# A change to a kernel

A Trainium2 kernel in Tile. Each change is traced through the code before it is run; then its result is given, and at the end why.

## The reference

~~~python
import math
import jax, jax.numpy as jnp
from jax import lax
import numpy as np
D_MODEL = 1024
BATCH = 1
SEQ = 1024
DEPTH = 1
MLSTM_HEADS = 4
MLSTM_HEAD_DIM = 256
MLSTM_WIDTH = MLSTM_HEADS * MLSTM_HEAD_DIM
CONV_WIDTH = 4
CHUNK = 64
POOL_WINDOWS = (2, 4, 8, 16)
POOL_GROUPS = len(POOL_WINDOWS)
POOL_GROUP_DIM = 128
POOL_WIDTH = POOL_GROUPS * POOL_GROUP_DIM
N_BRANCHES = 2
D_FF = int(math.ceil((8 * D_MODEL / 3) / 256) * 256)
EPS = 1e-6
SPLIT_SIZES = (2 * MLSTM_WIDTH, MLSTM_WIDTH, MLSTM_WIDTH, MLSTM_HEADS, MLSTM_HEADS, POOL_WIDTH, N_BRANCHES * D_MODEL)
N_IN = sum(SPLIT_SIZES)
kernel_name = "hybrid_mlstm_pool_gated_block"
def rms_norm(x, g):
    xf = x.astype(jnp.float32)
    y = xf * lax.rsqrt(jnp.mean(xf * xf, axis=-1, keepdims=True) + EPS)
    return (y * g.astype(jnp.float32)).astype(x.dtype)
def causal_depthwise_conv(u, w):
    c = u.shape[-1]
    return lax.conv_general_dilated(
        u, w[:, None, :].astype(u.dtype), window_strides=(1,), padding=[(CONV_WIDTH - 1, 0)],
        dimension_numbers=("NWC", "WIO", "NWC"), feature_group_count=c)
def mlstm_chunkwise(q, k, v, log_i, log_f):
    b_, s_, h_, dh = q.shape
    nc = s_ // CHUNK
    def to_chunks(t):
        return t.reshape(b_, nc, CHUNK, h_, -1).transpose(1, 0, 3, 2, 4)
    def gate_chunks(t):
        return t.reshape(b_, nc, CHUNK, h_).transpose(1, 0, 3, 2)
    causal = jnp.tril(jnp.ones((CHUNK, CHUNK), dtype=bool))
    def step(carry, xs):
        c_state, n_state, m_prev = carry
        qc, kc, vc, li, lf = xs
        bcum = jnp.cumsum(lf, axis=-1)
        dmat = jnp.where(causal, bcum[..., :, None] - bcum[..., None, :] + li[..., None, :], -jnp.inf)
        inter = bcum + m_prev[..., None]
        m = jnp.maximum(inter, jnp.max(dmat, axis=-1))
        dexp = jnp.exp(dmat - m[..., None])
        w_inter = jnp.exp(inter - m)
        s = jnp.einsum('bhld,bhsd->bhls', qc, kc) * dexp
        num = w_inter[..., None] * jnp.einsum('bhvk,bhlk->bhlv', c_state, qc) + jnp.einsum('bhls,bhsv->bhlv', s, vc)
        den = w_inter * jnp.einsum('bhk,bhlk->bhl', n_state, qc) + jnp.sum(s, axis=-1)
        h = num / jnp.maximum(jnp.abs(den), jnp.exp(-m))[..., None]
        b_last = bcum[..., -1]
        g = b_last[..., None] - bcum + li
        m_new = jnp.maximum(b_last + m_prev, jnp.max(g, axis=-1))
        w = jnp.exp(g - m_new[..., None])
        decay = jnp.exp(b_last + m_prev - m_new)
        c_state = decay[..., None, None] * c_state + jnp.einsum('bhsv,bhsk->bhvk', vc * w[..., None], kc)
        n_state = decay[..., None] * n_state + jnp.einsum('bhs,bhsk->bhk', w, kc)
        return (c_state, n_state, m_new), h
    init = (jnp.zeros((b_, h_, dh, dh), jnp.float32), jnp.zeros((b_, h_, dh), jnp.float32),
            jnp.zeros((b_, h_), jnp.float32))
    xs = (to_chunks(q), to_chunks(k), to_chunks(v), gate_chunks(log_i), gate_chunks(log_f))
    _, h = lax.scan(step, init, xs)
    return h.transpose(1, 0, 3, 2, 4).reshape(b_, s_, h_, dh)
def pool_mixer(p, w_pool, pool_scale):
    b_, s_, _ = p.shape
    pg = p.reshape(b_, s_, POOL_GROUPS, POOL_GROUP_DIM).astype(jnp.float32)
    cs = jnp.cumsum(pg, axis=1)
    t = jnp.arange(s_)
    outs = []
    for gi, w in enumerate(POOL_WINDOWS):
        csg = cs[:, :, gi]
        shifted = jnp.pad(csg, ((0, 0), (w, 0), (0, 0)))[:, :s_]
        cnt = jnp.minimum(t + 1, w).astype(jnp.float32)[None, :, None]
        outs.append((csg - shifted) / cnt - pg[:, :, gi])
    pooled = jnp.stack(outs, axis=2).astype(p.dtype)
    y = jnp.einsum('bsgc,gcd->bsgd', pooled, w_pool).reshape(b_, s_, POOL_WIDTH)
    return y * pool_scale
def setup_inputs(seed: int = 0) -> dict:
    key = jax.random.key(seed)
    ks = jax.random.split(key, 20)
    nrm = lambda k, shape, scale: jax.random.normal(k, shape, jnp.float32) * scale
    return {
        "x": nrm(ks[0], (BATCH, SEQ, D_MODEL), 1.0),
        "norm1_g": 1.0 + nrm(ks[1], (DEPTH, D_MODEL), 0.02),
        "w_in": nrm(ks[2], (DEPTH, D_MODEL, N_IN), D_MODEL ** -0.5),
        "conv_qk": nrm(ks[3], (DEPTH, CONV_WIDTH, 2 * MLSTM_WIDTH), CONV_WIDTH ** -0.5),
        "b_igate": nrm(ks[4], (DEPTH, MLSTM_HEADS), 0.1),
        "b_fgate": jnp.tile(jnp.linspace(3.0, 6.0, MLSTM_HEADS, dtype=jnp.float32)[None], (DEPTH, 1))
                   + nrm(ks[5], (DEPTH, MLSTM_HEADS), 0.1),
        "mh_norm_g": 1.0 + nrm(ks[6], (DEPTH, MLSTM_WIDTH), 0.02),
        "w_pool": nrm(ks[7], (DEPTH, POOL_GROUPS, POOL_GROUP_DIM, POOL_GROUP_DIM), POOL_GROUP_DIM ** -0.5),
        "pool_scale": 1.0 + nrm(ks[8], (DEPTH, POOL_WIDTH), 0.1),
        "w_branch_a": nrm(ks[9], (DEPTH, MLSTM_WIDTH, D_MODEL), MLSTM_WIDTH ** -0.5),
        "w_branch_b": nrm(ks[10], (DEPTH, POOL_WIDTH, D_MODEL), POOL_WIDTH ** -0.5),
        "b_gate": nrm(ks[11], (DEPTH, N_BRANCHES * D_MODEL), 0.01),
        "w_out": nrm(ks[12], (DEPTH, D_MODEL, D_MODEL), D_MODEL ** -0.5),
        "norm2_g": 1.0 + nrm(ks[13], (DEPTH, D_MODEL), 0.02),
        "w_ffn_gate": nrm(ks[14], (DEPTH, D_MODEL, D_FF), D_MODEL ** -0.5),
        "w_ffn_up": nrm(ks[15], (DEPTH, D_MODEL, D_FF), D_MODEL ** -0.5),
        "w_ffn_down": nrm(ks[16], (DEPTH, D_FF, D_MODEL), D_FF ** -0.5),
        "final_norm_g": 1.0 + nrm(ks[17], (D_MODEL,), 0.02),
    }
def reference(x, norm1_g, w_in, conv_qk, b_igate, b_fgate, mh_norm_g, w_pool, pool_scale,
              w_branch_a, w_branch_b, b_gate, w_out, norm2_g, w_ffn_gate, w_ffn_up, w_ffn_down,
              final_norm_g):
    b_, s_, _ = x.shape
    split_idx = list(np.cumsum(SPLIT_SIZES)[:-1])
    for l in range(DEPTH):
        h = rms_norm(x, norm1_g[l])
        z = h @ w_in[l]
        qk_pre, v, o_pre, i_pre, f_pre, pool_in, gate_pre = jnp.split(z, split_idx, axis=-1)
        qk = jax.nn.silu(causal_depthwise_conv(qk_pre, conv_qk[l]))
        q, k = jnp.split(qk, 2, axis=-1)
        heads = lambda t: t.reshape(b_, s_, MLSTM_HEADS, MLSTM_HEAD_DIM).astype(jnp.float32)
        qh = heads(q) * (MLSTM_HEAD_DIM ** -0.5)
        kh, vh = heads(k), heads(v)
        log_i = (i_pre + b_igate[l]).astype(jnp.float32)
        log_f = jax.nn.log_sigmoid((f_pre + b_fgate[l]).astype(jnp.float32))
        hm = mlstm_chunkwise(qh, kh, vh, log_i, log_f)
        hm = hm * lax.rsqrt(jnp.mean(hm * hm, axis=-1, keepdims=True) + EPS)
        hm = hm.reshape(b_, s_, MLSTM_WIDTH).astype(x.dtype) * mh_norm_g[l]
        y_a = (jax.nn.sigmoid(o_pre) * hm) @ w_branch_a[l]
        y_b = pool_mixer(pool_in, w_pool[l], pool_scale[l]) @ w_branch_b[l]
        g_a, g_b = jnp.split(jax.nn.sigmoid(gate_pre + b_gate[l]), N_BRANCHES, axis=-1)
        x = x + (g_a * y_a + g_b * y_b) @ w_out[l]
        h2 = rms_norm(x, norm2_g[l])
        x = x + (jax.nn.silu(h2 @ w_ffn_gate[l]) * (h2 @ w_ffn_up[l])) @ w_ffn_down[l]
    return rms_norm(x, final_norm_g)
_drawn_inputs = setup_inputs
def setup_inputs(seed=0):
    import zlib
    import numpy as np
    out = dict(_drawn_inputs(seed))
    spreads = {}
    factors = {'norm1_g': 3.864,
     'b_igate': 64.0,
     'mh_norm_g': 8.0,
     'b_gate': 21.437,
     'norm2_g': 4.108,
     'final_norm_g': 8.251}
    for name, (base, spread) in spreads.items():
        noise = np.random.default_rng([zlib.crc32(name.encode()), seed]).standard_normal(out[name].shape)
        drawn = base * np.exp(spread * noise) if base else spread * noise
        out[name] = __import__('jax').numpy.asarray(drawn.astype(out[name].dtype))
    for name, factor in factors.items():
        out[name] = (out[name] * factor).astype(out[name].dtype)
    return out
~~~

## The kernel

This version passes the check below. Parts that the changes do not touch are left out, as marked.

~~~python
# ... lines 1 to 4 stand in the diff
from concourse._compat import with_exitstack
F32 = mybir.dt.float32
F32R = mybir.dt.float32r
AF = mybir.ActivationFunctionType
ALU = mybir.AluOpType
P = 128
S = 1024
D = 1024
KT = D // P
KH = KT // 2
NT = S // P
NC = NT // 2
H = 4
DH = 256
CW = 4
WINDOWS = (2, 4, 8, 16)
PADW = 16
DFF = 2816
NFF = DFF // P
EPS = 1e-6
BANKS = {"mm": 6, "aux": 2}
EVZ = {"o": 4, "x": 4}
# ... lines 27 to 32 stand in the diff
A_END = 188
Z_Q, Z_K, Z_V, Z_O, Z_P, Z_GA, Z_GB = 0, 8, 16, 24, 32, 36, 44
Z_END = 52
ORDER = (
    (Z_V, 1), (Z_O, 0), (Z_Q, 0), (Z_O, 1), (Z_K, 0), (Z_V, 2), (Z_Q, 1), (Z_O, 2), (Z_K, 1), (Z_V, 3), (Z_Q, 2), (Z_O, 3),
    (Z_K, 2), (Z_GA, 0), (Z_Q, 3), (Z_GA, 1), (Z_K, 3), (Z_GA, 2), (Z_P, 0), (Z_GA, 3), (Z_P, 1), (Z_GB, 0), (Z_GB, 1),
# ... lines 39 to 45 stand in the diff
    const = pool(ctx, "const", 1)
    rawp = pool(ctx, "rawp", 4)
    psp = ctx.enter_context(tc.tile_pool(name="psp", bufs=6, space=bass.MemoryType.PSUM))
    dram = ctx.enter_context(tc.tile_pool(name="dram", bufs=1, space=bass.MemoryType.DRAM))
    cst = const.tile([P, C_END], F32, name="cst")
    par = const.tile([P, A_END], F32, name="par")
    nc.sync.dma_start(out=par, in_=params)
    ident = cst[:, C_ID:C_ID + P]
    tri = cst[:, C_TRI:C_TRI + P]
    ones = cst[:, C_ONE:C_ONE + P]
    nhalf = const.tile([P, NT], F32, name="nhalf")
    nc.gpsimd.memset(nhalf, -0.5)
    rsb = const.tile([P, S], F32, name="rsb")
    rs1 = const.tile([P, NT], F32, name="rs1")
    enm = const.tile([P, NT, H], F32, name="enm")
    cd = const.tile([P, 3, NT, H], F32, name="cd")
    e_get = const.tile([P, NT, H], F32, name="e_get")
    e_put = const.tile([P, NT, H], F32, name="e_put")
    e_keep = const.tile([P, NC, H], F32, name="e_keep")
    z_d = dram.tile([Z_END, P, S], F32, name="z_d")
    x2_d = dram.tile([KT, P, S], F32, name="x2_d")
    g_d = dram.tile([NFF, P, S], F32, name="g_d")
    r_d = dram.tile([H, S], F32, name="r_d")
    yb_d = dram.tile([KT, P, S], F32, name="yb_d")
    m_d = dram.tile([H, NT + 1], F32, name="m_d")
    def col(base, j):
        return par[:, base + j:base + j + 1]
    def halves(t):
        return [t[:, 0:512], t[:, 512:1024]]
    def bank(tag="mm"):
# ... lines 76 to 86 stand in the diff
        n = src.shape[-1]
        split(hi[:, :n], lo[:, :n], src)
        return hi, lo
# ... lines 90 to 96 stand in the diff
            l = [w[:, w0 + k * P:w0 + (k + 1) * P] for w in wt]
            r = [act(k, half) for half in range(2)]
            for a, b in ((0, 0), (0, 1), (1, 0)):
                for half in range(2):
                    nc.tensor.matmul(
                        ps[half], lhsT=l[a], rhs=r[half][b],
                        start=(k == 0 and (a, b) == (0, 0)), stop=(k == nk - 1 and a == 1),
                    )
        return ps
# ... lines 106 to 147 stand in the diff
                l = [a[:, i, kp * P:(kp + 1) * P] for i in range(2)]
                r = [T[b][kp][:, i, :] for i in range(2)]
                mm3(ps, l, r, start and kp == 0, kp == KH - 1, True)
        A, B, C = bank(), bank(), bank()
        product(A, ws[0], "b11", True)
        nc.scalar.copy(out=o1[0], in_=A)
        product(C, ws[1], "d1", True)
        nc.scalar.copy(out=o2[1], in_=C)
        product(A, ws[2], "d2", False)
        nc.scalar.copy(out=o1[1], in_=A)
        product(B, ws[3], "b21", True)
        nc.vector.tensor_add(out=o1[0], in0=B, in1=o1[0])
        product(A, ws[4], "d3", False)
        nc.vector.tensor_add(out=o2[1], in0=A, in1=o2[1])
        product(C, ws[5], "b22", False)
# ... lines 163 to 181 stand in the diff
        nc.vector.tensor_scalar(out=ms, in0=ss, scalar1=1.0 / D, scalar2=EPS, op0=ALU.mult, op1=ALU.add)
# ... lines 183 to 189 stand in the diff
            nc.scalar.copy(out=dst[:, i * 512:(i + 1) * 512], in_=ps)
    def token_sums(sq, n):
        ps = bank("aux")
        for t in range(n):
            nc.tensor.matmul(ps[:, t:t + 1], lhsT=sq[:, t * P:(t + 1) * P], rhs=ones[:, 0:1], start=True, stop=True)
        return ps[:, 0:n]
    with ExitStack() as c1:
        tp = pool(c1, "tz", 1)
        sp = pool(c1, "sz", 12, "right")
        sfp = pool(c1, "sfz", 1, "right")
        ev = pool(c1, "evz", 1, "right")
        sm = pool(c1, "smz", 1, "right")
        def etile(tag="e"):
            return ev.tile([P, SLOT], F32, tag=tag, name=tag, bufs=EVZ[tag])
        T = {b: [tp.tile([P, 2, 512], F32R, name=f"z{b}{k}") for k in range(KH)] for b in reversed(OPS)}
        wif = sp.tile([P, KT, P], F32R, tag="s", name="wif")
        nc.vector.memset(wif.bitcast(F32), 0.0)
        w8 = par[:, A_IF:A_IF + 8 * KT].rearrange("p (k e) -> p k e", e=8)
        operand_if = wif[:, :, 0:8], wif[:, :, 8:16]
        split(*operand_if, w8)
        xg, b12, wt = {}, [], []
        gps = [bank() for _ in range(2)]
        pss = [[bank() for _ in range(2)] for _ in range(2)]
        for kp in range(KH):
            for i in range(2):
                k = kp + i * KH
                t = etile("ox"[i])[:, :S]
                nc.sync.dma_start(out=t, in_=xt[k])
                if i == 0:
                    nc.vector.tensor_scalar_mul(out=t, in0=t, scalar1=col(A_N1, k))
                else:
                    nc.scalar.activation(out=t, in_=t, func=AF.Copy, scale=col(A_N1, k))
                xg[k] = t
# ... lines 223 to 229 stand in the diff
                k = kp + i * KH
                act = ((T["b11"], b12), (T["b21"], T["b22"]))[i]
                for half in range(2):
                    r = [act[half][kp][:, a, :] for a in range(2)]
                    for a in range(2):
                        nc.tensor.matmul(gps[half], lhsT=wif[:, k, :], rhs=r[a], start=k == 0 and a == 0, stop=k == KT - 1 and a == 1)
                    for f in range(2):
# ... lines 237 to 243 stand in the diff
            nc.scalar.copy(out=halves(grow)[half], in_=gps[half][0:16, :])
        o = [etile("o"), etile("o")]
        for f in range(2):
            for half in range(2):
                nc.scalar.copy(out=o[f][:, half * 512:(half + 1) * 512], in_=pss[f][half])
            nc.scalar.dma_start(out=z_d[Z_V + f], in_=o[f][:, :S])
        ss = sm.tile([P, NT], F32, name="ss1")
        for t in range(NT):
            r = etile("x")[:, :S]
            nc.sync.dma_start(out=r, in_=x[t * P:(t + 1) * P, :])
            nc.scalar.activation(out=r, in_=r, func=AF.Square, accum_out=ss[:, t:t + 1])
        inverse_rms(sm, ss, rs1)
        along_rows(rsb, rs1, etile("x"), NT)
        rsb2 = halves(rsb)
        ps = bank("aux")
        gps = ps[:, 0:NT * 16].rearrange("p (t e) -> p t e", e=16)
        for t in range(NT):
            nc.tensor.transpose(out=gps[:, t, :], in_=grow[:, t * P:(t + 1) * P], identity=cst[0:16, C_ID:C_ID + 16])
        gsb = sm.tile([P, NT, 8], F32, name="gsb")
        nc.scalar.copy(out=gsb, in_=gps[:, :, 0:8])
        nc.vector.tensor_add(out=gsb, in0=gps[:, :, 8:16], in1=gsb)
        def gates():
            for t in range(NT):
                nc.vector.tensor_scalar_mul(out=gsb[:, t, :], in0=gsb[:, t, :], scalar1=rs1[:, t:t + 1])
            fb = sm.tile([P, NT, H], F32, name="fb")
            li = sm.tile([P, NT, H], F32, name="li")
            for hh in range(H):
                nc.vector.tensor_scalar(out=li[:, :, hh], in0=gsb[:, :, hh], scalar1=col(A_BIF, hh), scalar2=None, op0=ALU.add)
                nc.vector.tensor_scalar(out=fb[:, :, hh], in0=gsb[:, :, H + hh], scalar1=col(A_BIF, H + hh), scalar2=None, op0=ALU.add)
            ab = sm.tile([P, NT, H], F32, name="ab")
            nc.vector.scalar_tensor_tensor(out=ab, in0=fb, scalar=-1.0, in1=fb, op0=ALU.mult, op1=ALU.min)
# ... lines 275 to 318 left out
            here, after = mt[:, 0:NT:2, :], mt[:, 2:NT + 1:2, :]
# ... lines 320 to 330 left out
        jobs = []
        def z_job(j, follow, pad=0):
# ... lines 333 to 347 left out
        def conv_silu(j, tiles, outs, last):
            normalise(outs, last)
            for i, pre in enumerate(tiles):
                nc.vector.memset(pre[:, 0:CW - 1], 0.0)
                acc = etile("x")[:, :S]
# ... lines 353 to 366 left out
        def pooling(j, tiles, outs, last):
            normalise(outs, last)
            pooled = []
            for i, pb in enumerate(tiles):
# ... lines 371 to 380 left out
                po = etile("x")[:, :S]
                nc.vector.tensor_mul(out=po[:, :w], in0=s[:, PADW:PADW + w], in1=cst[:, C_INV:C_INV + w])
                nc.vector.tensor_sub(out=po[:, :w], in0=po[:, :w], in1=pb[:, PADW:PADW + w])
                nc.vector.scalar_tensor_tensor(out=po[:, w:], in0=s[:, PADW + w:], scalar=1.0 / w, in1=pb[:, PADW + w:], op0=ALU.mult, op1=ALU.subtract)
                pooled.append((j + i, g, po))
            def pool_maps():
                wpl = sp.tile([P, 2, 512], F32R, tag="s", name="wpl")
                operand(wpl, load(w_pool, 512))
                for j, g, po in pooled:
                    for half in range(2):
                        t = sp.tile([P, 2, 512], F32R, tag="s", name="pt")
                        operand(t, halves(po)[half])
                        ps = bank()
                        mm3(ps, [wpl[:, a, g * P:(g + 1) * P] for a in range(2)], [t[:, a, :] for a in range(2)], True, True)
                        nc.scalar.activation(out=halves(po)[half], in_=ps, func=AF.Copy, scale=col(A_PS, g))
                    nc.scalar.dma_start(out=z_d[j], in_=po)
            return pool_maps
        kinds = {Z_Q: (conv_silu, CW - 1), Z_K: (conv_silu, CW - 1), Z_V: (values,), Z_O: (sigmoid,),
# ... lines 399 to 405 stand in the diff
    wp = pool(c3, "wp", 4, "right")
    ya = []
    with ExitStack() as c4:
        t1 = pool(c4, "t1", 1)
        rc = pool(c4, "rc", 6)
        kp_ = pool(c4, "kp", 3)
        qp = pool(c4, "qp", 3)
# ... lines 413 to 424 left out
        def feature_parts(pl, tag, src):
            t = pl.tile([P, 2, 2, 256], F32R, tag=tag, name=tag)
            split(t[:, 0], t[:, 1], src)
            return t
        def turned(dst, raw, scales):
            ps = bank("aux")
            for i in range(2):
                for f in range(2):
                    nc.tensor.transpose(out=ps[:, i * 256 + f * P:i * 256 + (f + 1) * P], in_=raw[:, f, i * P:(i + 1) * P], identity=ident)
            for i in range(2):
                src = ps[:, i * 256:(i + 1) * 256]
                hi, lo = dst[:, 0, i, 0:DH], dst[:, 1, i, 0:DH]
                nc.scalar.activation(out=hi, in_=src, func=AF.Copy, scale=scales[i])
                nc.vector.scalar_tensor_tensor(out=lo, in0=src, scalar=scales[i], in1=hi.bitcast(F32), op0=ALU.mult, op1=ALU.subtract)
        def prepare(h, c):
            raw = chunk(Z_K, h, c)
# ... lines 441 to 452 left out
        def scores(h, c, it):
# ... lines 454 to 462 left out
            pl = pp.tile([P, 512], F32R, tag="p", name="pl")
# ... lines 464 to 490 left out
        def attend(h, c, it, state):
# ... lines 492 to 520 left out
            rs = t2.tile([P, 2], F32, tag="rs", name="rs")
# ... lines 522 to 558 left out
        todo = list(range(KT))
        state = None
        for n, (h, c) in enumerate(items):
            prepare_item(n + 2)
            if c == 0:
                ya.append(tuple(big.tile([P, 2, S], F32R, tag="b", name=nm) for nm in ("yah", "yal")))
            nxt = update(h, c, its[n], state) if c < NC - 1 else None
# ... lines 566 to 568 left out
            state = nxt
            for _ in range(YB[n]):
                second_branch(todo.pop(0))
    mgp = pool(c3, "mgp", 16, "right")
    c8 = ExitStack()
    gp = pool(c8, "gp", 2)
    def gate(tag, src):
        t = gp.tile([P, S], F32, tag=tag, name=tag)
        nc.sync.dma_start(out=t, in_=src)
        return t
    mg = []
    for j in range(KT):
        wa = parts(wp, "w", load(w_a[j]), "wa")
        ga, gb, yb = gate("ga", z_d[Z_GA + j]), gate("gb", z_d[Z_GB + j]), gate("yb", yb_d[j])
        nc.vector.tensor_mul(out=gb, in0=gb, in1=yb)
        ps = project(wa, lambda k, half: [halves(a[:, k % 2, :])[half] for a in ya[k // 2]])
        hi, lo = (mgp.tile([P, S], F32R, tag="m", name=n) for n in ("mgh", "mgl"))
        for half in range(2):
            t = halves(ga)[half]
            nc.vector.tensor_mul(out=t, in0=ps[half], in1=t)
            nc.vector.tensor_add(out=t, in0=t, in1=halves(gb)[half])
            split(halves(hi)[half], halves(lo)[half], t)
# ... lines 591 to 603 stand in the diff
                xj = load(xt[j])
                ps = project(wo, lambda k, half: [halves(a)[half] for a in mg[k]])
                for half in range(2):
                    t = halves(xj)[half]
# ... lines 608 to 613 stand in the diff
                    nc.scalar.activation(out=xs, in_=xj, func=AF.Square)
                    nc.vector.tensor_add(out=sq, in0=sq, in1=xs)
# ... lines 616 to 640 stand in the diff
                nc.scalar.activation(out=z, in_=z, func=AF.Silu)
# ... lines 642 to 700 stand in the diff
def _constants(np):
    c = np.zeros((P, C_END), np.float32)
    c[:, C_ID:C_ID + P] = np.eye(P, dtype=np.float32)
    c[:, C_TRI:C_TRI + P] = np.triu(np.ones((P, P), np.float32))
    c[:, C_ONE:C_ONE + P] = 1.0
    c[:, C_INV:C_INV + 16] = 1.0 / np.arange(1, 17, dtype=np.float32)
    return c
def kernel(**inputs):
    import numpy as np
    import concourse.bacc as bacc
    from concourse.bass_utils import run_bass_kernel_spmd
    a = {n: np.asarray(v) for n, v in inputs.items()}
    w_in = a["w_in"][0]
    fm = np.concatenate([w_in[:, 0:4096], w_in[:, 4104:6664]], axis=1)
    w_if = w_in[:, 4096:4104].reshape(KT, P, 8).transpose(1, 0, 2).reshape(P, 64)
    b_if = np.broadcast_to(np.concatenate([a["b_igate"][0], a["b_fgate"][0]]), (P, 8))
    col = lambda v: v.reshape(-1, P).T
    conv = a["conv_qk"][0].reshape(CW, 16, P).transpose(2, 1, 0).reshape(P, 64)
    arrays = {
        "x": a["x"][0],
        "xt": a["x"][0].T.reshape(KT, P, S),
        "consts": _constants(np),
        "params": np.concatenate([
            col(a["norm1_g"][0]), conv, col(a["mh_norm_g"][0]), col(a["pool_scale"][0]), col(a["b_gate"][0]),
            col(a["norm2_g"][0]), col(a["final_norm_g"]), w_if, b_if], axis=1),
        "w_fm": _columns(fm, np),
        "w_pool": a["w_pool"][0].transpose(1, 0, 2).reshape(P, 512),
        "w_a": _columns(a["w_branch_a"][0], np),
        "w_b": _columns(a["w_branch_b"][0], np).reshape(4, 2, P, 512).transpose(0, 2, 1, 3).reshape(4, P, 1024),
        "w_out": _columns(a["w_out"][0], np),
        "w_gate": _columns(a["w_ffn_gate"][0], np),
        "w_up": _columns(a["w_ffn_up"][0], np),
        "w_down": a["w_ffn_down"][0].reshape(NFF, P, D),
        "w_downc": _columns(a["w_ffn_down"][0], np),
    }
    nc = bacc.Bacc("TRN2", target_bir_lowering=False, num_devices=1, dynamic_dma_scratch_size=1024)
    feed, args = {}, []
    for name, v in arrays.items():
# ... lines 739 to 746 stand in the diff
~~~

## The check

Each version is built for the chip and then run in the instruction-level simulator with its race detector on. The run must end, and the outputs must be finite and agree with the reference within bounds. A version can fail by a data race, a semaphore race, a deadlock, NaN or inf, wrong values, a read of memory that it has not written, or a refusal by the build. The simulator fills memory that was never written with NaN and refuses most reads of bytes that still belong to an earlier tile. Tile gives a tile its slot at its first write; tiles of one tag take their slots in the order in which the code first writes them, while other ready work may be reordered; a deadlock over slots is found when the kernel is built.

## Change 1, to the kernel above

~~~diff
--- before.py
+++ after.py
@@ -1,4 +1,5 @@
 from contextlib import ExitStack
+from functools import partial
 import concourse.bass as bass
 import concourse.tile as tile
 from concourse import mybir
@@ -27,6 +28,7 @@
 YB = (0, 1, 0, 1, 0, 1, 0, 1, 0, 1, 0, 0, 0, 0, 1, 2)
 VW = DH + 2
 SLOT = PADW + S
+EARLY = 2
 C_ID, C_TRI, C_ONE, C_INV = 0, 128, 256, 384
 C_END = C_INV + 16
 A_N1, A_CONV, A_MH, A_PS, A_BG, A_N2, A_NF, A_IF, A_BIF = 0, 8, 72, 80, 84, 100, 108, 116, 180
@@ -39,7 +41,7 @@
     (Z_GB, 2), (Z_GB, 3),
 )
 @with_exitstack
-def tile_hybrid_block(ctx, tc, x, xt, consts, params, w_fm, w_pool, w_a, w_b, w_out, w_gate, w_up, w_down, w_downc, out):
+def tile_hybrid_block(ctx, tc, x, xt, consts, params, w_fm, w_pool, w_a, w_b, w_out, w_gate, w_up, w_down, w_downc, out, out_rows):
     nc = tc.nc
     def pool(stack, name, bufs, side="left"):
         return stack.enter_context(tc.tile_pool(name=name, bufs=bufs, side=side, reuse_waits="tile"))
@@ -76,11 +78,11 @@
         return psp.tile([P, 512], F32, tag=tag, name=tag, bufs=BANKS[tag])
     def load(src, n=S):
         raw = rawp.tile([P, S], F32, tag="raw", name="raw")
-        nc.sync.dma_start(out=raw[:, :n], in_=src)
+        load.last = nc.sync.dma_start(out=raw[:, :n], in_=src)
         return raw[:, :n]
     def split(hi, lo, src):
-        nc.scalar.copy(out=hi, in_=src)
-        nc.vector.tensor_sub(out=lo, in0=src, in1=hi.bitcast(F32))
+        hi_made = nc.scalar.copy(out=hi, in_=src)
+        split.last = hi_made.ins, nc.vector.tensor_sub(out=lo, in0=src, in1=hi.bitcast(F32)).ins
     def parts(pl, tag, src, name):
         hi = pl.tile([P, S], F32R, tag=tag, name=name + "h")
         lo = pl.tile([P, S], F32R, tag=tag, name=name + "l")
@@ -90,7 +92,7 @@
     def mm3(out, l, r, start, stop, resume=False):
         nc.tensor.matmul(out, lhsT=l[0], rhs=r[0], start=start, stop=False, skip_group_check=resume)
         nc.tensor.matmul(out, lhsT=l[0], rhs=r[1], start=False, stop=False, skip_group_check=resume)
-        nc.tensor.matmul(out, lhsT=l[1], rhs=r[0], start=False, stop=stop, skip_group_check=resume)
+        mm3.last = nc.tensor.matmul(out, lhsT=l[1], rhs=r[0], start=False, stop=stop, skip_group_check=resume)
     def project(wt, act, nk=KT, w0=0):
         ps = [bank() for _ in range(2)]
         for k in range(nk):
@@ -106,42 +108,44 @@
     OPS = ("b11", "d1", "d2", "b21", "d3", "b22", "d4")
     def operand(dst, src):
         split(dst[:, 0, :], dst[:, 1, :], src)
-    def plain_operands(T, kp, lo_k, hi_k):
-        operand(T["b11"][kp], halves(lo_k)[0])
-        operand(T["b21"][kp], halves(hi_k)[0])
-        operand(T["b22"][kp], halves(hi_k)[1])
-    def differences(T, kp, lo_k, hi_k):
-        (b11, b12), (b21, b22) = halves(lo_k), halves(hi_k)
+    def first_difference(T, kp, lo_k):
+        b11, b12 = halves(lo_k)
         nc.vector.tensor_sub(out=b11, in0=b12, in1=b11)
         operand(T["d1"][kp], b11)
+    def other_operands(T, kp, lo_k, hi_k, plain=True):
+        (b11, b12), (b21, b22) = halves(lo_k), halves(hi_k)
+        nc.vector.tensor_sub(out=b11, in0=b22, in1=b11)
+        yield operand(T["d2"][kp], b11)
+        if plain:
+            yield operand(T["b21"][kp], b21)
         nc.vector.tensor_sub(out=b12, in0=b22, in1=b12)
-        operand(T["d3"][kp], b12)
-        nc.vector.tensor_sub(out=b22, in0=b22, in1=b11)
-        operand(T["d2"][kp], b22)
-        nc.vector.tensor_sub(out=b21, in0=b22, in1=b21)
-        operand(T["d4"][kp], b21)
-    def left_operands(sp, sfp, r0, r1):
+        yield operand(T["d3"][kp], b12)
+        if plain:
+            yield operand(T["b22"][kp], b22)
+        nc.vector.tensor_sub(out=b21, in0=b11, in1=b21)
+        yield operand(T["d4"][kp], b21)
+    def left_operands(sps, sfp, r0, r1):
         (a11, a12), (a21, a22) = halves(r0), halves(r1)
         s1 = sfp.tile([P, 512], F32, tag="sf", name="sf")
-        def op(src):
-            t = sp.tile([P, 2, 512], F32R, tag="s", name="s")
+        def op(src, n=1):
+            t = sps[n].tile([P, 2, 512], F32R, tag="s", name="s")
             operand(t, src)
             return t
-        ws = [op(a11)]
+        yield op(a11, 0)
         nc.vector.tensor_add(out=s1, in0=a21, in1=a22)
-        ws.append(op(s1))
+        w = op(s1, 0)
         nc.vector.tensor_sub(out=a21, in0=a11, in1=a21)
         nc.vector.tensor_sub(out=a11, in0=s1, in1=a11)
-        ws.append(op(a11))
-        ws.append(op(a12))
-        ws.append(op(a21))
+        yield w
+        yield op(a11)
+        yield op(a12)
+        yield op(a21)
         nc.vector.tensor_sub(out=a12, in0=a12, in1=a11)
-        ws.append(op(a12))
-        t = sp.tile([P, 2, 512], F32R, tag="s", name="s")
+        yield op(a12, 2)
+        t = sps[2].tile([P, 2, 512], F32R, tag="s", name="s")
         nc.scalar.activation(out=t[:, 0, :], in_=a22, func=AF.Copy, scale=-1.0)
         nc.vector.scalar_tensor_tensor(out=t[:, 1, :], in0=a22, scalar=-1.0, in1=t[:, 0, :].bitcast(F32), op0=ALU.mult, op1=ALU.subtract)
-        ws.append(t)
-        return ws
+        yield t
     def products(T, ws, o1, o2):
         def product(ps, a, b, start):
             for kp in range(KH):
@@ -163,19 +167,18 @@
         nc.vector.tensor_add(out=o1[1], in0=C, in1=o1[1])
         product(A, ws[6], "d4", False)
         return A
-    def pipeline(T, sp, sfp, jobs):
+    def pipeline(T, left, jobs, ws=None):
         after = None
-        ws = left_operands(sp, sfp, *(load(w) for w in jobs[0][0]))
+        ws = ws or left(jobs[0])
         for n, (_, outputs, follow) in enumerate(jobs):
-            nxt = left_operands(sp, sfp, *(load(w) for w in jobs[n + 1][0])) if n + 1 < len(jobs) else None
+            nxt = left(jobs[n + 1]) if n + 1 < len(jobs) else None
             outs = outputs()
             last = products(T, ws, *(halves(o) for o in outs))
             if after is not None:
                 after()
             after = follow(outs, last)
             ws = nxt
-        if after is not None:
-            after()
+        return after
     def inverse_rms(pl, ss, rs):
         n = ss.shape[-1]
         ms = pl.tile([P, n], F32, tag="ms", name="ms")
@@ -183,7 +186,7 @@
         nc.gpsimd.tensor_tensor(out=rs, in0=ms, in1=nhalf[:, 0:n], op=ALU.pow)
     def along_rows(dst, rs, diag, n):
         for t in range(n):
-            nc.vector.tensor_scalar_mul(out=diag[:, t * P:(t + 1) * P], in0=ident, scalar1=rs[:, t:t + 1])
+            nc.scalar.activation(out=diag[:, t * P:(t + 1) * P], in_=ident, func=AF.Copy, scale=rs[:, t:t + 1])
         for i in range(n // 4):
             ps = bank("aux")
             nc.tensor.matmul(ps, lhsT=ones, rhs=diag[:, i * 512:(i + 1) * 512], start=True, stop=True)
@@ -223,7 +226,9 @@
             t = sp.tile([P, 2, 512], F32R, tag="s", name="b12")
             operand(t, halves(xg[kp])[1])
             b12.append(t)
-            plain_operands(T, kp, xg[kp], xg[kp + KH])
+            operand(T["b11"][kp], halves(xg[kp])[0])
+            operand(T["b21"][kp], halves(xg[kp + KH])[0])
+            operand(T["b22"][kp], halves(xg[kp + KH])[1])
             if kp == 0:
                 wt = [parts(sp, "s", load(w_fm[Z_V + f]), "wv") for f in range(2)]
             for i in range(2):
@@ -237,7 +242,8 @@
                         l = [w[:, k * P:(k + 1) * P] for w in wt[f]]
                         mm3(pss[f][half], l, r, k == 0, k == KT - 1)
         for kp in range(KH):
-            differences(T, kp, xg[kp], xg[kp + KH])
+            first_difference(T, kp, xg[kp])
+            list(other_operands(T, kp, xg[kp], xg[kp + KH], False))
         nc.sync.dma_start(out=cst, in_=consts)
         grow = etile("x")[0:16, :S]
         for half in range(2):
@@ -399,7 +405,7 @@
                  Z_P: (pooling, PADW), Z_GA: (sigmoid,), Z_GB: (sigmoid,)}
         for base, i in ORDER:
             z_job(base + 2 * i, *kinds[base])
-        pipeline(T, sp, sfp, jobs)
+        pipeline(T, lambda job: list(left_operands((sp, sp, sp), sfp, *(load(w) for w in job[0]))), jobs)
     c2 = ctx.enter_context(ExitStack())
     big = pool(c2, "big", 10)
     c3 = ctx.enter_context(ExitStack())
@@ -591,13 +597,17 @@
         mg.append((hi, lo))
     c8.close()
     c2.close()
+    c9 = ctx.enter_context(ExitStack())
     with ExitStack() as c5:
-        tp = pool(c5, "tf", 1)
-        T = {b: [tp.tile([P, 2, 512], F32R, name=f"f{b}{k}") for k in range(KH - 1)] for b in OPS}
+        tp = pool(c9, "tf", 1)
+        T = {b: [tp.tile([P, 2, 512], F32R, name=f"f{b}{k}") for k in range(KH - (b not in ("b11", "d1")))] for b in OPS}
+        sp0 = pool(c9, "sf0", 2)
+        sfp = pool(c9, "sff", 1)
+        sq = pool(c9, "sqp", 1).tile([P, S], F32, name="sq")
+        sps = [sp0, None, None]
+        ffn = [(w_gate[j], w_up[j]) for j in range(NFF)]
         with ExitStack() as c6:
             xp = pool(c6, "xp", 3)
-            dfp = pool(c6, "dfp", 1)
-            sq = dfp.tile([P, S], F32, name="sq")
             pending = None
             for n, j in enumerate(a + b for a in range(KH) for b in (0, KH)):
                 wo = parts(wp, "w", load(w_out[j]), "wo")
@@ -608,6 +618,9 @@
                     nc.vector.tensor_add(out=t, in0=ps[half], in1=t)
                 nc.sync.dma_start(out=x2_d[j], in_=xj)
                 xs = xp.tile([P, S], F32, tag="xs", name="xs")
+                if j == KT - 1:
+                    nc.vector.tensor_scalar_mul(out=xs, in0=xj, scalar1=col(A_N2, j))
+                    break
                 if n == 0:
                     nc.scalar.activation(out=sq, in_=xj, func=AF.Square)
                 else:
@@ -616,25 +629,37 @@
                 nc.vector.tensor_scalar_mul(out=xs, in0=xj, scalar1=col(A_N2, j))
                 if j < KH:
                     pending = xs
+                    operand(T["b11"][j], halves(xs)[0])
+                    first_difference(T, j, xs)
+                    if j == KH - 1:
+                        later = left_operands(sps, sfp, *(load(w) for w in ffn[0]))
+                        ws = [next(later) for _ in range(2)]
                     continue
-                if j == KT - 1:
-                    break
-                plain_operands(T, j - KH, pending, xs)
-                differences(T, j - KH, pending, xs)
+                list(other_operands(T, j - KH, pending, xs))
             c3.close()
             sm = pool(c5, "smf", 1, "right")
+            ev = pool(c5, "evf", 8, "right")
             tq = pool(c5, "tq", 1, "right")
             for b in OPS:
-                T[b].append(tq.tile([P, 2, 512], F32R, name=f"f{b}{KH - 1}"))
-            plain_operands(T, KH - 1, pending, xs)
-            differences(T, KH - 1, pending, xs)
-            rs = sm.tile([P, NT], F32, name="rs2")
-            inverse_rms(sm, token_sums(sq, NT), rs)
-            along_rows(rsb, rs, sq, NT)
-        sp = pool(c5, "sf", 12, "right")
-        sfp = pool(c5, "sff", 1, "right")
-        ev = pool(c5, "evf", 8, "right")
+                if len(T[b]) < KH:
+                    T[b].append(tq.tile([P, 2, 512], F32R, name=f"f{b}{KH - 1}"))
+            sps[1] = pool(c5, "sf1", 6, "right")
+            made = other_operands(T, KH - 1, pending, xs)
+            for _ in range(3):
+                next(made)
+                ws.append(next(later))
+            list(made)
+        sps[2] = pool(c5, "sf2", 4, "right")
+        ws.extend(later)
+        made_last = split.last
         def gated(j, outs, u1):
+            if j == 0:
+                with tc.issue_after(made_last[0]), tc.issue_after(made_last[1]), tc.issue_after(mm3.last.ins):
+                    nc.scalar.activation(out=xj, in_=xj, func=AF.Square)
+                    nc.vector.tensor_add(out=sq, in0=sq, in1=xj)
+                    rs = sm.tile([P, NT], F32, name="rs2")
+                    inverse_rms(sm, token_sums(sq, NT), rs)
+                    along_rows(rsb, rs, sq, NT)
             (z1, z2), (_, u2) = (halves(o) for o in outs)
             for z, u, r in ((z2, u2, rsb2[1]), (z1, u1, rsb2[0])):
                 nc.vector.tensor_mul(out=z, in0=z, in1=r)
@@ -642,59 +667,101 @@
                 nc.vector.tensor_mul(out=z, in0=z, in1=r)
                 nc.vector.tensor_mul(out=z, in0=u, in1=z)
             nc.sync.dma_start(out=g_d[j], in_=outs[0])
-        pipeline(T, sp, sfp, [
-            ((w_gate[j], w_up[j]), lambda: [ev.tile([P, S], F32, tag="e", name="e") for _ in range(2)], lambda outs, last, j=j: gated(j, outs, last))
-            for j in range(NFF)])
-    with ExitStack() as c7:
+        def follow(j, outs, u1):
+            if j == NFF - 1:
+                return lambda: gated(j, outs, u1)
+            gated(j, outs, u1)
+        left = lambda job: list(left_operands(sps, sfp, *(load(w) for w in job[0])))
+        last = pipeline(T, left, [
+            (ffn[j], lambda: [ev.tile([P, S], F32, tag="e", name="e") for _ in range(2)], partial(follow, j))
+            for j in range(NFF)], ws)
+        c9.close()
+        c7 = ctx.enter_context(ExitStack())
         dp = pool(c7, "dp", 6)
         gp = pool(c7, "gp", 6)
-        x3p = pool(c7, "x3p", 1)
-        sm = pool(c7, "smd", 2)
-        gp1 = pool(c7, "gp1", NFF, "right")
-        gT = []
-        for half in range(2):
-            hs = slice(half * 512, (half + 1) * 512)
-            def hidden(k, half):
-                raw = load(g_d[k, :, half * 512:(half + 1) * 512], 512)
-                t = (gp1 if half else gp).tile([P, 2, 512], F32R, tag="g", name="g")
-                operand(t, raw)
-                return t
-            ps = {}
-            if half == 0:
-                ps = {j: bank("mm" if j < 6 else "aux") for j in range(KT)}
-                for k in range(NFF):
-                    w = parts(dp, "d", load(w_down[k]), "wd")
-                    g = hidden(k, 0)
-                    gT.append(hidden(k, 1))
-                    for j in range(KT):
-                        mm3(ps[j], [a[:, j * P:(j + 1) * P] for a in w], [g[:, a, :] for a in range(2)], k == 0, k == NFF - 1)
-            x3 = []
-            acc = sm.tile([P, 512], F32, tag="acc", name="acc")
-            for j in range(KT):
-                if half == 1:
-                    ps[j] = bank()
-                    for k0 in range(0, NFF, 8):
-                        n = min(8, NFF - k0)
-                        w = parts(dp, "d", load(w_downc[j, :, k0 * P:(k0 + n) * P], n * P), "wd")
-                        for i in range(n):
-                            k = k0 + i
-                            mm3(ps[j], [a[:, i * P:(i + 1) * P] for a in w], [gT[k][:, a, :] for a in range(2)], k == 0, k == NFF - 1)
-                r = x3p.tile([P, 512], F32, name=f"x3_{half}_{j}")
-                nc.sync.dma_start(out=r, in_=x2_d[j, :, hs])
-                nc.vector.tensor_add(out=r, in0=ps[j], in1=r)
-                x3.append(r)
-                if j == 0:
-                    nc.scalar.activation(out=acc, in_=r, func=AF.Square)
-                else:
-                    sq = sm.tile([P, 512], F32, tag="sq", name="sq")
-                    nc.scalar.activation(out=sq, in_=r, func=AF.Square)
-                    nc.vector.tensor_add(out=acc, in0=acc, in1=sq)
-            rs = sm.tile([P, 4], F32, tag="rs", name="rs3")
-            inverse_rms(sm, token_sums(acc, 4), rs)
-            along_rows(halves(rsb)[half], rs, acc, 4)
-            for j in range(KT):
-                nc.vector.scalar_tensor_tensor(out=x3[j], in0=x3[j], scalar=col(A_NF, j), in1=halves(rsb)[half], op0=ALU.mult, op1=ALU.mult)
-                nc.sync.dma_start(out=out[j, :, hs], in_=x3[j])
+        def hidden(pl, k, half):
+            t = pl.tile([P, 2, 512], F32R, tag="g", name="g")
+            operand(t, load(g_d[k, :, half * 512:(half + 1) * 512], 512))
+            return t
+        def first(k):
+            return parts(dp, "d", load(w_down[k]), "wd"), hidden(gp, k, 0)
+        ready = [first(k) for k in range(EARLY)]
+        last()
+    x3p = pool(c7, "x3p", KT)
+    sm = pool(c7, "smd", 2)
+    gp1 = pool(c7, "gp1", NFF, "right")
+    op = pool(c7, "op", 4, "right")
+    def residual(j, half, ps):
+        r = x3p.tile([P, 512], F32, tag="x3", name="x3")
+        with tc.issue_after(load.last.ins):
+            nc.sync.dma_start(out=r, in_=x2_d[j, :, half * 512:(half + 1) * 512])
+        nc.vector.tensor_add(out=r, in0=ps, in1=r)
+        return r
+    def square(r):
+        sq = sm.tile([P, 512], F32, tag="sq", name="sq")
+        nc.scalar.activation(out=sq, in_=r, func=AF.Square)
+        return sq
+    ps = [bank("mm" if j < 6 else "aux") for j in range(KT)]
+    gT = []
+    for k in range(NFF):
+        w, g = ready.pop(0) if ready else first(k)
+        gT.append(hidden(gp1, k, 1))
+        for j in range(KT):
+            mm3(ps[j], [a[:, j * P:(j + 1) * P] for a in w], [g[:, a, :] for a in range(2)], k == 0, k == NFF - 1)
+    x3 = [residual(j, 0, ps[j]) for j in range(KT)]
+    acc = square(x3[0])
+    for r in x3[1:]:
+        sq = square(r)
+        nc.vector.tensor_add(out=sq, in0=acc, in1=sq)
+        acc = sq
+    rs = sm.tile([P, 4], F32, tag="rs", name="rs3")
+    inverse_rms(sm, token_sums(acc, 4), rs)
+    along_rows(rsb2[0], rs, acc, 4)
+    for j, r in enumerate(x3):
+        nc.vector.scalar_tensor_tensor(out=r, in0=r, scalar=col(A_NF, j), in1=rsb2[0], op0=ALU.mult, op1=ALU.mult)
+        nc.sync.dma_start(out=out[j], in_=r)
+    x3, rows = [], []
+    def turn(t, j0, tag):
+        ps = bank(tag)
+        for j in range(4):
+            nc.tensor.transpose(out=ps[:, j * P:(j + 1) * P], in_=x3[j0 + j][:, t * P:(t + 1) * P], identity=ident)
+        rows.append((t, j0, ps))
+    for j in range(KT):
+        ps = bank()
+        for k0 in range(0, NFF, 8):
+            n = min(8, NFF - k0)
+            w = parts(dp, "d", load(w_downc[j, :, k0 * P:(k0 + n) * P], n * P), "wd")
+            for i in range(n):
+                k = k0 + i
+                mm3(ps, [a[:, i * P:(i + 1) * P] for a in w], [gT[k][:, a, :] for a in range(2)], k == 0, k == NFF - 1)
+        r = residual(j, 1, ps)
+        sq = square(r)
+        nc.scalar.activation(out=r, in_=r, func=AF.Copy, scale=col(A_NF, j))
+        x3.append(r)
+        if j == KT - 1:
+            break
+        if j > 0:
+            nc.vector.tensor_add(out=sq, in0=acc, in1=sq)
+        acc = sq
+        if j == KT - 3:
+            for t in range(4):
+                turn(t, 0, "mm")
+    sums = bank("aux")
+    for t in range(4):
+        for i, s in enumerate((acc, sq)):
+            nc.tensor.matmul(sums[:, t:t + 1], lhsT=s[:, t * P:(t + 1) * P], rhs=ones[:, 0:1], start=i == 0, stop=i == 1, skip_group_check=True)
+    for t in range(4):
+        turn(t, 4, ("mm", "mm", "aux", "mm")[t])
+    rs = sm.tile([P, 4], F32, tag="rs", name="rs3")
+    inverse_rms(sm, sums[:, 0:4], rs)
+    done = {t: op.tile([P, D], F32, tag="o", name="o") for t in range(4)}
+    for n, (t, j0, ps) in enumerate(rows):
+        o = done[t][:, j0 * P:j0 * P + 512]
+        if n % 2:
+            nc.scalar.activation(out=o, in_=ps, func=AF.Copy, scale=rs[:, t:t + 1])
+        else:
+            nc.vector.tensor_scalar_mul(out=o, in0=ps, scalar1=rs[:, t:t + 1])
+        nc.sync.dma_start(out=out_rows[t * P:(t + 1) * P, j0 * P:j0 * P + 512], in_=o)
 def _columns(w, np):
     r, c = w.shape
     return np.ascontiguousarray(w.reshape(r // P, P, c // P, P).transpose(2, 1, 0, 3).reshape(c // P, P, r))
@@ -739,8 +806,10 @@
         v = np.ascontiguousarray(v)
         feed[f"in_{name}"] = v
         args.append(nc.dram_tensor(f"in_{name}", v.shape, mybir.dt.from_np(v.dtype), kind="ExternalInput").ap())
-    args.append(nc.dram_tensor("out_0", (KT, P, S), F32, kind="ExternalOutput").ap())
+    args.append(nc.dram_tensor("out_0", (KT, P, 512), F32, kind="ExternalOutput").ap())
+    args.append(nc.dram_tensor("out_1", (512, D), F32, kind="ExternalOutput").ap())
     with tile.TileContext(nc, schedule_with_timeline_sim=True) as tc:
         tile_hybrid_block(tc, *args)
     r = run_bass_kernel_spmd(nc, [feed], core_ids=[0])
-    return np.ascontiguousarray(r.results[0]["out_0"].reshape(D, S).T).reshape(1, S, D)
+    o = r.results[0]
+    return np.concatenate([o["out_0"].reshape(D, 512).T, o["out_1"]]).reshape(1, S, D)
~~~

### Trace

1. The diff in order.
   - Import of `partial`; `EARLY = 2`; parameter `out_rows`.
   - `load.last`, `split.last` and `mm3.last` keep instruction handles.
   - `plain_operands`/`differences` become `first_difference` and the generator `other_operands`; `left_operands` becomes a generator over three pools.
   - `pipeline` takes `left` and `ws`, and returns the last `after` uncalled.
   - `along_rows` builds its diagonal on ScalarE.
   - FFN set-up: `c9` with `tf` (23 tiles), `sf0`, `sff`, `sqp`; right side `smf`, `evf`, `tq`, `sf1`, `sf2`; the RMS work moves into `gated(0)`.
   - Tail: two weight/hidden pairs prefetched, `last()` deferred, second half transposed into `out_rows` through PSUM tags `mm` and `aux`.
   - Host: two outputs, concatenated.

2. Operand algebra. Formerly d1 = b12-b11, d3 = b22-b12, d2 = b22-d1, d4 = d2-b21. Now `first_difference` leaves d1 in b11; `out=b11, in0=b22, in1=b11` gives d2 in b11; `out=b12, in0=b22, in1=b12` gives d3 from an untouched b22; `out=b21, in0=b11, in1=b21` gives d4. The plain copies of b21 and b22 come before b21 is overwritten, and b22 never is. For b11, `operand(T["b11"][j], ...)` precedes the difference. The values are identical.

3. Does ignoring `pipeline`'s return lose work in the first phase? The old code ran `after()` at the end. `ORDER` ends with `(Z_GB, 3)`, whose kind is `sigmoid`; its body is left out. The printed deferred follower is `pool_maps` from `pooling`, and `(Z_P, 1)` is followed by more jobs, so the loop calls it. No printed line gives `sigmoid` a deferred part. In the FFN, `follow` returns a lambda only for j = 21; `last` holds it and `last()` runs it. Jobs 0 to 20 call `gated` directly.

4. Generator trips in the FFN set-up. The j order is 0,4,1,5,2,6,3,7. At j = 3, `later` loads gate and up of job 0, and two `next` calls use both `sf0` slots. At j = 7 the loop breaks after `xs` is made. `T["b11"]` and `T["d1"]` already have 4 entries; the other five lists have 3 and get one from `tq`. Three turns of `next(made)`, `next(later)` make d2, b21, d3 and ws[2..4] in `sf1`; `list(made)` makes b22 and d4. `sps[2]` is assigned before `ws.extend(later)`, which makes ws[5], ws[6]. Generators look up `sps[n]` when run, so `None` is never used.

5. Do slots deadlock? `rawp` has 4. After j = 7 it holds gate0, up0, wo7 and xj7; xj7 stays until `gated(0)`. Wo7 frees after `parts`, gate0 and up0 after `later`; job 1 gets two slots. Job 2's loads need job 1's left operands finished or xj7 released. `sf0` has two slots at two per job, so job 1's first operand waits for products(0) to consume ws[0]. Products(0) needs only T, ws, banks and `evf`, none of which wait on job 1. The TensorE work of `gated(0)` is issued behind `mm3.last`, then products(0)'s final matmul. A middle job, n = 10, repeats it: `sf1` 6 slots at 3, `sf2` 4 at 2, `sf0` 2 at 2. No cycle appears.

6. The issue edges: ScalarE and VectorE work behind `made_last` (the a12 split of job 0), TensorE work behind products(0). All point backwards in code. `gated(0)` squares xj in place after its store and the `xs` multiply, adds into `sq`, then forms `rs2` and `rsb` before `z` uses `rsb2`. The names `sq`, `xj`, `sm` still have their FFN bindings then; the tail rebinds `sq` and `sm` later, and `last()` is j = 21, which skips that block.

7. Space in bytes. Before padding to 32 bytes, const is 1600+752+32+4096+32+128+384+128+128+64 = 7344; with `rawp` 23728. During w_out: 94208+8192+2048+4096+12288 = 120832 left, 16384+65536 right: 226480. After `c3.close()`: 144560+64+32768+20480+24576 = 222448. After `c6`: 132272+77888+16384 = 226544. The Trainium skill gives 224 KiB active, 229376, less the descriptor scratch; `dynamic_dma_scratch_size=1024` leaves 228352 if it is counted per partition. The first phase already needs 222896 plus `smz`, which shows the usual 16 KiB is not reserved. The margin after `c6` is about 1,600 bytes. The tail is about 200000. Left and right pools close last-in first-out on each side.

8. PSUM in the tail. First half: six `mm` and two `aux`; `last()` precedes them and frees job 21's bank. Second half: at j = 5 four `mm` banks take turns 0 to 3 and stay; j = 6 and j = 7 rotate through the other two. Afterwards `sums` takes `aux`, turns (0,4),(1,4) take the two freed `mm`, (2,4) takes `aux`, (3,4) needs a seventh `mm`. Could that hang? It waits for one of the six held `mm` banks to be copied out, which needs only `rs`, from `sums`, whose matmuls precede the turn on TensorE. It resolves.

9. `sums`: for each t, start with `acc`, then accumulate `sq`. By the Trainium skill's PSUM page a start clears bits over the whole bank, not data. Each column's pair is adjacent, so column t is finished before t+1 clears the bits; finished columns keep data. At j = 7 the break leaves acc = squares 0..6 and sq = square 7, exactly `smd`'s two `sq` slots.

10. Tail values. `square(r)` precedes the in-place scale by `col(A_NF, j)`. Transposes put tokens on partitions, so `rs[:, t:t + 1]` is the right per-partition scalar. j0 = 0 and 4 write columns 0..511 and 512..1023 of `done[t]`, disjoint. `x3p` has 8 slots; a second-half tile waits for the first half's store. Each row block has its own bank, so alternating ScalarE and VectorE evacuation never shares one. GpSimd reads only `ms` and `nhalf` in SBUF.

11. Host: `out_0` is (8,128,512), reshaped to (1024,512) and transposed to tokens 0..511; `out_1` supplies 512..1023. Argument order matches the signature.

12. Forecast. The riskiest accesses are xj7 held in `rawp` across the start of the FFN, and the seventh `mm` bank. The first closes because products(0) depends on no later load; the second because `sums` is issued before `turn(t, 4, ...)`. What remains is a tight space total and the unseen body of `sigmoid`. The version is expected to pass.

Verdict before the run: it passes the check (chance of passing: 82 in 100).

### Result

The version passed the check.

## Why change 1 passed

A near version gave wrong values:

~~~text
output 0 (1, 1024, 1024): relative error 1.137e+00 (under 2e-2 is asked for); farthest at (0, 617, 437): 124.66690826416016 for 40.46151351928711
~~~

From that version to this one (the hunks that bear on the fault; 12 others are left out):

~~~diff
--- before.py
+++ after.py
@@ -724,6 +748,6 @@
                 turn(t, 0, "mm")
     sums = bank("aux")
-    for i, s in enumerate((acc, sq)):
-        for t in range(4):
+    for t in range(4):
+        for i, s in enumerate((acc, sq)):
             nc.tensor.matmul(sums[:, t:t + 1], lhsT=s[:, t * P:(t + 1) * P], rhs=ones[:, 0:1], start=i == 0, stop=i == 1, skip_group_check=True)
     for t in range(4):
~~~

The easiest place to break is the shared bank `sums = bank("aux")`, where four two-matmul groups sit in columns 0 to 3 of the same quadrants. The PSUM skill page gives the deciding rule: a start matmul clears the written-bits of the whole 2 KiB bank on the quadrants it writes, not the data, and a later matmul without start overwrites where the bit is clear. `for t in range(4):` outside `for i, s in enumerate((acc, sq)):` finishes column t before column t+1 starts.

The near version nests them the other way. Its four starts run first, so those for t = 1, 2, 3 clear the bits of columns 0, 1 and 2. The `sq` matmuls then overwrite those three columns, and only column 3 still adds. Tokens 512 to 895 are scaled from feature block 7 alone, so `rs` is too large, by about sqrt(8) = 2.83 if the blocks are equal.

The message fits: token 617 is 512 + 105, so t = 0, and 124.67 / 40.46 is 3.08. `skip_group_check=True` stands in both versions. The 12 hunks left out also differ and no run isolates the loop order.

On a chip. No chip run of this version is shown, and a pass in the simulator leaves that open.

The trace in hindsight. The forecast was right. Step 9 decided it: it cites the bank-wide clear and notes that "Each column's pair is adjacent". Step 12 then ranks xj7 and the seventh `mm` bank as riskiest and leaves this place out.

Step 10 is false in "Each row block has its own bank": eight blocks use six `mm` banks and one `aux`, seven in all, so (3,4) reuses one, as step 8 says. The copy-out that frees the slot orders that reuse.

The space sums, before padding, recount as written: 7344, 226480, 222448, 226544, 222896. That the margin exists rested on a reading of `dynamic_dma_scratch_size=1024`; the pass settles that the build fits, and also the doubts over slots and banks. Step 3 rested on the unprinted `sigmoid` body; the pass settles it for the simulator.

To carry over. When several accumulation groups share a PSUM bank and quadrant, run the loop nest by hand and check that no group's start matmul falls between another group's start and its last accumulating matmul, even where their columns are disjoint.
